# A change to a kernel

A Trainium2 kernel in raw Bass for eight cores. Each change is traced through the code before it is run; then its result is given, and at the end why.

## The inputs

From the reference program:

~~~python
D_MODEL = 4096
BATCH = 8
SEQ = 2048
DEPTH = 1
DEC_BATCH = 32
DEC_SEQ = 32
PAST_LEN = 2048
CHUNK = 64
GMLP_CHUNK = 128
D_A = D_MODEL // 2
G_A = 8
HEAD_DIM = 128
N_HEADS = D_MODEL // 256
N_KV_HEADS = N_HEADS // 4
ROT_DIM = HEAD_DIM // 4
N_IDX_HEADS = 16
IDX_DIM = 64
IDX_ROT = IDX_DIM // 4
TOPK_MAX = 256
QBLOCK = 64
ROPE_THETA = 500000.0
D_FF = 256 * ((8 * D_MODEL // 3 + 255) // 256)
CONV_WIDTH = 3
EPS = 1e-6
IN_SIZES = (D_A, D_A, N_HEADS * HEAD_DIM, N_KV_HEADS * HEAD_DIM, N_KV_HEADS * HEAD_DIM,
            N_IDX_HEADS * IDX_DIM, IDX_DIM, N_IDX_HEADS, D_MODEL, D_MODEL)
IN_COLS = sum(IN_SIZES)
kernel_name = "hybrid_gmlp_dsa_convffn_stream_step"
def setup_inputs(seed: int = 0) -> dict:
    key = jax.random.key(seed)
    ks = jax.random.split(key, 24)
    f32 = jnp.float32
    def nrm(k, shape, scale=1.0):
        return jax.random.normal(k, shape, f32) * scale
    return {
        "x_prompt": nrm(ks[0], (BATCH, SEQ, D_MODEL)),
        "x_sample": nrm(ks[1], (DEC_BATCH, DEC_SEQ, D_MODEL)),
        "cache_k": nrm(ks[2], (DEPTH, DEC_BATCH, PAST_LEN, N_KV_HEADS, HEAD_DIM)),
        "cache_v": nrm(ks[3], (DEPTH, DEC_BATCH, PAST_LEN, N_KV_HEADS, HEAD_DIM)),
        "cache_kidx": nrm(ks[4], (DEPTH, DEC_BATCH, PAST_LEN, IDX_DIM)),
        "state_ffn_conv": nrm(ks[5], (DEPTH, DEC_BATCH, CONV_WIDTH - 1, 2 * D_FF)),
        "norm_attn_g": 1.0 + nrm(ks[6], (DEPTH, D_MODEL), 0.02),
        "w_in": nrm(ks[7], (DEPTH, D_MODEL, IN_COLS), D_MODEL ** -0.5),
        "gmlp_norm_g": 1.0 + nrm(ks[8], (DEPTH, D_A), 0.02),
        "gmlp_ws": nrm(ks[9], (DEPTH, G_A, GMLP_CHUNK, GMLP_CHUNK), GMLP_CHUNK ** -0.5),
        "gmlp_b": nrm(ks[10], (DEPTH, G_A, GMLP_CHUNK), 0.02),
        "w_branch_a": nrm(ks[11], (DEPTH, D_A, D_MODEL), D_A ** -0.5),
        "w_branch_b": nrm(ks[12], (DEPTH, N_HEADS * HEAD_DIM, D_MODEL), (N_HEADS * HEAD_DIM) ** -0.5),
        "w_out": nrm(ks[13], (DEPTH, D_MODEL, D_MODEL), D_MODEL ** -0.5),
        "norm_ffn_g": 1.0 + nrm(ks[14], (DEPTH, D_MODEL), 0.02),
        "w_up": nrm(ks[15], (DEPTH, D_MODEL, 2 * D_FF), D_MODEL ** -0.5),
        "conv_w": nrm(ks[16], (DEPTH, CONV_WIDTH, 2 * D_FF), CONV_WIDTH ** -0.5),
        "conv_b": nrm(ks[17], (DEPTH, 2 * D_FF), 0.02),
        "w_down": nrm(ks[18], (DEPTH, D_FF, D_MODEL), D_FF ** -0.5),
        "norm_final_g": 1.0 + nrm(ks[19], (D_MODEL,), 0.02),
    }
~~~

## The kernel

This version passes the check below. Parts that the changes do not touch are left out, as marked.

~~~python
import numpy as np
import ml_dtypes
from contextlib import ExitStack
import concourse.bass as bass
import concourse.mybir as mybir
from concourse.bass_utils import run_bass_kernel_spmd
F32 = mybir.dt.float32
BF16 = mybir.dt.bfloat16
ALU = mybir.AluOpType
AF = mybir.ActivationFunctionType
AX = mybir.AxisListType
D = 4096
# ... lines 13 to 15 left out
NT = N // 128
# ... lines 17 to 31 left out
TOKG = [(0, 512), (512, 512), (1024, 512), (1536, 512), (2048, 128)]
# ... lines 33 to 57 left out
class Sem:
# ... lines 59 to 67 left out
    def tick(self, event):
        self.value += self.by
        assert event not in self.new, (self.name, event)
        self.new[event] = self.value
        return self.handle, self.by
    def at(self, event):
        if self.known is None:
            return self.handle, 1
        return self.handle, self.base + self.table[event]
    def has(self, event):
        return event in self.table
    def last(self):
        if self.known is None:
            return self.handle, 1
        return self.handle, self.base + max(self.table.values())
def build_program():
    counted = {}
    _build(counted)
    nc, _ = _build(counted)
    return nc
def _build(counted):
# ... lines 89 to 91 left out
    def sem(name, by=1, before=None):
        handle = before.handle if before is not None else st.enter_context(nc.semaphore(name))
        s = Sem(handle, name, by, counted, before)
        sems.append(s)
        return s
    def dsem(name, before=None):
# ... lines 98 to 142 left out
    hTd1 = dscr("hTd1", [2, 128, 32, 512], BF16)
# ... lines 144 to 154 left out
    banks = [nc.alloc_psum_tensor("bank%d" % i, [128, 512], F32) for i in range(8)]
    def bank16(i):
        return banks[i][:].bitcast(BF16)
# ... lines 158 to 166 left out
    QB = AR.alloc([32768], BF16)
    PG = AR.alloc([36864], BF16)
    WR = [AR.alloc([32, 128], BF16) for _ in range(4)]
    O_Q, O_P, O_G = base_mark, base_mark + 65536, base_mark + 131072
    O_W, O_M = O_G + 8192, AR.mark()
# ... lines 172 to 178 left out
    hq = [QB[:, 0:16384], QB[:, 16384:32768], PG[:, 0:16384], PG[:, 16384:32768], PG[:, 32768:36864]]
    hq = [a.rearrange("p (k n) -> p k n", k=32) for a in hq]
    def at(off, shape, dt):
        n = 1
        for s in shape:
            n *= s
        bpe = 2 if dt == BF16 else 4
        assert off % 4 == 0 and off + n * bpe <= ARENA_F32 * 4
        a = arena_t[:][:, off // 4:(off + n * bpe + 3) // 4]
        if dt == BF16:
            a = a.bitcast(BF16)
        a = a[:, 0:n]
        if len(shape) == 2:
            a = a.rearrange("p (a b) -> p a b", a=shape[0])
        elif len(shape) == 3:
            a = a.rearrange("p (a b c) -> p a b c", a=shape[0], b=shape[1])
        return a
    def hspot(t, k0, nk):
        g = min(t // 4, 4)
        c = (t - 4 * g) * 128
        return hq[g][:, k0:k0 + nk, c:c + 128]
    GH = [(0, 1), (2, 3, 4)]
# ... lines 201 to 239 left out
    def s1_sums_act(e, t):
        for p in range(8):
# ... lines 242 to 248 left out
            e.activation(out=banks[6 + p % 2][:, :], in_=xb(t, p // 4)[:, (p % 4) * 512:(p % 4) * 512 + 512], func=AF.Square,
                         accum_out=nst[:, t % 2, p:p + 1]).then_inc(*ss1_ok.tick((t, p)))
    def s1_root_act(e, t):
        e.wait_ge(*sum1_ok.at(t))
        e.activation(out=nst[:, t % 2, 9:10], in_=nst[:, t % 2, 8:9], func=AF.Sqrt, scale=1.0 / D, bias=EPS
# ... lines 254 to 262 left out
    def s1_rows_dve(e, t, p):
# ... lines 264 to 272 left out
        e.scalar_tensor_tensor(out=hb[p % 2], in0=xb(t, p // 2)[:, (p % 2) * 1024:(p % 2) * 1024 + 1024],
                               scalar=nst[:, t % 2, 10:11], in1=g_bc[:, p * 1024:(p + 1) * 1024], op0=ALU.mult, op1=ALU.mult
                               ).then_inc(*hb_ok.tick((t, p)))
    def s1_turned_dve(e, t, p):
        e.wait_ge(*tr1_ok.at((t, p)))
        e.tensor_copy(out=hspot(t, 8 * p, 8), in_=bank16(4 + p % 2).rearrange("p (a b) -> p a b", a=8)).then_inc(*ev1D.tick((t, p)))
    def s1_turned_act(e, t, p):
        e.wait_ge(*tr1_ok.at((t, p)))
        e.activation(out=hspot(t, 8 * p, 8), in_=bank16(4 + p % 2).rearrange("p (a b) -> p a b", a=8), func=AF.Copy
                     ).then_inc(*ev1A.tick((t, p)))
    def s1_turn_pe(e, t, p):
        e.wait_ge(*hb_ok.at((t, p)))
        own = (ev1A, ev1D)[p % 2]
        if p >= 2:
            e.wait_ge(*own.at((t, p - 2)))
        elif t:
            e.wait_ge(*own.at((t - 1, p + 2)))
        for j in range(8):
            tr = e.transpose(out=bank16(4 + p % 2)[:, j * 128:(j + 1) * 128], in_=hb[p % 2][:, j * 128:(j + 1) * 128],
# ... lines 292 to 331 left out
    hT_st, wsgd_st = dsem("hT_st"), dsem("wsgd_st")
# ... lines 333 to 346 left out
    def s2_mm_pe(e, u):
# ... lines 348 to 356 left out
        for kc in range(32):
            mm = e.matmul(banks[g % 4][:, 0:w], lhsT=hspot(t, kc, 1)[:, 0, :], rhs=TW[i % 3][:, kc, 0:w],
# ... lines 359 to 366 left out
    def s2_turn_pe(e, u):
# ... lines 368 to 371 left out
        for b in range(1 if tb[u[0]][0] == "kw" else 2):
            tr = e.transpose(out=bank16(4 + j % 2)[:, b * 128:(b + 1) * 128], in_=cb_of(u)[:, b * 128:(b + 1) * 128],
                             identity=identb)
        tr.then_inc(*tr2_ok.tick(u))
    def s2_act(e, u):
        i, t = u
        g, w, kind = no2[u], width2(u), tb[u[0]][0]
        bank = banks[g % 4]
# ... lines 380 to 385 left out
        if has_raw(u):
# ... lines 387 to 391 left out
            e.activation(out=raw_of(u)[:, 0:w], in_=bank[:, 0:w], func=AF.Copy).then_inc(*raw_ok.tick(u))
        if kind == "kw":
            e.wait_ge(*raw_ok.at(u))
            wi = raw_of(u)[:, 64:80]
            if t == 0:
                e.wait_ge(*cbv_st[0].last())
                e.wait_ge(*cbv_st[1].last())
            e.activation(out=wabs[:, t, :], in_=wi, func=AF.Abs, scale=WSC).then_inc(*wab_ok.tick(t))
# ... lines 400 to 404 left out
        if u == (7, NT - 1):
            e.wait_ge(*sum1_ok.at("va"))
            e.activation(out=rsva, in_=rsva, func=AF.Sqrt, scale=1.0 / DA, bias=EPS).then_inc(*sd1_ok.tick("va"))
# ... lines 408 to 415 left out
    def s2_rope_pool(e, u):
# ... lines 417 to 424 left out
        cos = tab[:, t, 0:half].unsqueeze(1).to_broadcast([128, nh, half])
        sin = tab[:, t, half:2 * half].unsqueeze(1).to_broadcast([128, nh, half])
# ... lines 427 to 432 left out
        e.tensor_tensor(out=tt[0], in0=x1, in1=cos, op=ALU.mult)
        e.tensor_tensor(out=tt[1], in0=x2_, in1=sin, op=ALU.mult)
        e.tensor_tensor(out=tt[2], in0=x2_, in1=cos, op=ALU.mult)
        e.tensor_tensor(out=tt[3], in0=x1, in1=sin, op=ALU.mult).then_inc(*rope_mul.tick(u))
# ... lines 437 to 439 left out
    def s2_cast_dve(e, u):
# ... lines 441 to 452 left out
        if kind == "va":
            e.wait_ge(*(raw_ok if has_raw(u) else sq2_ok).at(u))
            e.tensor_copy(out=cb_of(u), in_=banks[no2[u] % 4][:, 0:256]).then_inc(*cb_ok.tick(u))
            return
        e.wait_ge(*(raw_ok if kind == "v" else rope_ok).at(u))
        if kind == "kw":
            e.tensor_copy(out=cb_of(u)[:, 0:128].rearrange("p (a d) -> p a d", a=2),
                          in_=raw_of(u)[:, 0:64].unsqueeze(1).to_broadcast([128, 2, 64])).then_inc(*cb_ok.tick(u))
        elif kind == "qi":
# ... lines 462 to 464 left out
            e.tensor_tensor(out=cb_of(u).rearrange("p (h d) -> p h d", h=4), in0=raw_of(u).rearrange("p (h d) -> p h d", h=4),
                            in1=wabs[:, t, h0:h0 + 4].unsqueeze(2).to_broadcast([128, 4, 64]), op=ALU.mult
# ... lines 467 to 469 left out
    def s2_turned_dve(e, u):
# ... lines 471 to 475 left out
        e.tensor_copy(out=tst[j % 4][:, 0:nb, :], in_=bank16(4 + j % 2)[:, 0:nb * 128].rearrange("p (a b) -> p a b", a=nb)
# ... lines 477 to 495 left out
    def s2_turned_store_sp(e, u):
# ... lines 497 to 501 left out
        if kind == "kw":
            dst = kiTd[:, cols].unsqueeze(1)
# ... lines 504 to 591 left out
                tw_load(e, i + 2)
            elif i == NB - 2:
                e.wait_ge(*mm2.at((NB - 3, NT - 1)))
                ring_upto(e, 2)
            else:
                s3_early_pool(e)
            for t in range(NT):
                if i != 8:
                    s2_rope_pool(e, (i, t))
        e.wait_ge(*mm2.at((NB - 1, NT - 1)))
        ring_upto(e, 4)
    def s2_sp(e):
        s1_load(e, 0)
        e.dma_start(out=g_bc, in_=g_attn.partition_broadcast(128)).then_inc(*g_ld.tick(0))
        s1_load(e, 1)
        for t in range(NT + 1):
            if t + 2 < NT:
                s1_load(e, t + 2)
            if t:
                for i in range(2):
# ... lines 612 to 621 stand in the diff
                e.wait_ge(*wsg_ok.at(NT - 1))
                e.dma_start(out=wsgd[:, :], in_=wsg[:, NT - 1, :]).then_inc(*wsgd_st.tick(0))
            if units2[g] == (NB - 1, 3):
                s3_early_sp(e)
        for u in units2[-3:]:
            s2_turned_store_sp(e, u)
    units3 = [(c, g) for c in range(16) for g in range(5)]
    wT, wTs, bias_bc = at(O_M, [8, 128], F32), at(O_M + 4096, [8, 128], F32), at(O_M + 8192, [8, 128], F32)
    bias_row = at(O_M + 8192, [1024], F32)
    gncol = at(O_M + 12288, [16], F32)
    vp, gp = at(O_M + 12352, [256], F32), at(O_M + 13376, [256], F32)
    astg = [at(O_M + 14400, [512], BF16), at(O_M + 35840, [512], BF16)]
    vabc = [at(O_M + 29440, [NT, 128], BF16), at(O_M + 16384, [NT, 128], BF16)]
    wmr = [at(O_M + 20736, [NT, 128], BF16), at(O_M + 25088, [NT, 128], BF16)]
    st3 = at(O_M + 33792, [512], F32)
    w3_ld, wTs_ld, b3_ld, gnc_ld = dsem("w3_ld"), dsem("wTs_ld"), dsem("b3_ld"), dsem("gnc_ld")
    vabc_ld, vp_ld, vn_st = [dsem("vabc_ld%d" % i) for i in range(2)], dsem("vp_ld"), dsem("vn_st")
    a_st = [dsem("a_st%d" % i) for i in range(2)]
    wT_ok, wTs_zero, wmr_ok, mm3, mms3, st3_ok, a_ok, vn_ok = (sem("wT_ok"), sem("wTs_zero"), sem("wmr_ok"), sem("mm3"),
                                                               sem("mms3"), sem("st3_ok"), sem("a_ok"), sem("vn_ok"))
# ... lines 642 to 644 left out
    def vabc_load(e, c):
        if c == 0:
            for s in cbv_st + cb_st:
                e.wait_ge(*s.last())
        elif c == 1:
            e.wait_ge(*mm2.last())
            e.wait_ge(*tst_ok.last())
            for s in tst_st + raw_st:
                e.wait_ge(*s.last())
# ... lines 654 to 665 left out
    def s3_sp(e):
        vabc_load(e, 1)
        for k, (c, g) in enumerate(units3):
            tk0, ntk = TOKG[g]
# ... lines 670 to 684 left out
    def wmr_pool(e, q):
        if q >= 2:
            e.wait_ge(*mms3.at((2 * q - 3, 4)))
        else:
            e.wait_ge(*tst_ok.last())
            e.wait_ge(*rope_ok.last())
# ... lines 691 to 693 left out
            for s in tst_st + raw_st:
                e.wait_ge(*s.last())
        for t in range(NT):
            i = e.tensor_scalar(out=wmr[q % 2][:, t, :], in0=(wTs if t == NT - 1 else wT)[:, q, :], scalar1=rsva[:, t:t + 1],
                                scalar2=None, op0=ALU.mult)
# ... lines 699 to 705 left out
    def s3_u_pe(e, k):
        c, g = units3[k]
        ntk = TOKG[g][1]
# ... lines 709 to 712 left out
        elif k == 0:
            e.wait_ge(*raw_ok.last())
        for kc in range(32):
            mm = e.matmul(banks[k % 4][:, 0:ntk], lhsT=slot_at(("gm", c))[:, kc, :], rhs=hq[g][:, kc, :],
                          start=(kc == 0), stop=(kc == 31))
        mm.then_inc(*mm3.tick((c, g)))
    def s3_mix_pe(e, k):
# ... lines 720 to 722 left out
        elif k == 0:
            e.wait_ge(*tst_ok.last())
# ... lines 725 to 727 left out
        for j, t in enumerate(tiles_of(g)):
            mm = e.matmul(banks[4 + k % 4][:, j * 128:(j + 1) * 128], lhsT=vabc[c % 2][:, t, :], rhs=wmr[(c // 2) % 2][:, t, :],
# ... lines 730 to 737 left out
    def s3_dve(e):
# ... lines 739 to 742 left out
        for k, (c, g) in enumerate(units3):
            ntk = TOKG[g][1]
            if g < 4:
                sp_, bias = (banks[4 + k % 4][:, 0:512].rearrange("p (r i) -> p r i", r=4),
                             bias_bc[:, c // 2, :].unsqueeze(1).to_broadcast([128, 4, 128]))
                tmp3 = st3.rearrange("p (r i) -> p r i", r=4)
            else:
                sp_, bias = (banks[4 + k % 4][:, 0:128].rearrange("p (r i) -> p r i", r=4),
                             bias_bc[:, c // 2, 0:32].unsqueeze(1).to_broadcast([128, 4, 32]))
# ... lines 752 to 755 left out
            e.scalar_tensor_tensor(out=tmp3, in0=sp_, scalar=gncol[:, c:c + 1], in1=bias, op0=ALU.mult, op1=ALU.add
# ... lines 757 to 760 left out
            e.tensor_tensor(out=astg[k % 2][:, 0:ntk], in0=banks[k % 4][:, 0:ntk], in1=st3[:, 0:ntk], op=ALU.mult
                            ).then_inc(*a_ok.tick((c, g)))
            if c < 8 and g == 3:
                e.wait_ge(*vp_ld.at((c, 1)))
                e.scalar_tensor_tensor(out=vp, in0=vp, scalar=rsva[:, NT - 1:NT], in1=gp, op0=ALU.mult, op1=ALU.mult
# ... lines 766 to 768 left out
    TS = NT - 1
# ... lines 770 to 785 left out
    rtb = [at(O_P + 62848, [512], BF16), at(O_P + 63872, [512], BF16)]
    th = at(O_M + 28864, [512], F32)
    bo = [at(O_M + 30912 + 1024 * i, [4, 128], BF16) for i in range(2)]
    bTn = at(O_M + 32960, [512], BF16)
    gst = [at(O_M + 33984 + 1024 * i, [512], BF16) for i in range(3)]
    mxs = at(O_M + 37056, [2, 5], F32)
    nm, sm, rc, mx8 = (at(O_M + 37096, [4], F32), at(O_M + 37112, [8], F32), at(O_M + 37144, [2, 4], F32),
                       at(O_M + 37176, [8], F32))
    bTv = bTd.rearrange("(dc p) n -> p dc n", p=128)
    FB, LB, ZB, SB_, TB, OB = (0, 1), (2, 3), 4, 5, 6, 7
    def chunks4(t):
        if t == TS:
            return [(k0, 512) for k0 in range(0, PAST, 512)] + [(PAST, 32)]
        return [(k0, min(512, 128 * (t + 1) - k0)) for k0 in range(0, 128 * (t + 1), 512)]
    def pieces4(t):
        return 3 if t == TS else t // 8 + 1
    fill_units = [(0, c, g) for c in range(61) for g in GH[0]] + [(0, c, g) for g in GH[0] for c in range(61, 64)]
    fill_units += [(1, c, g) for g in GH[1] for c in range(2)] + [(1, c, g) for c in range(2, 64) for g in GH[1]]
    NF = 32 * len(fill_units)
    fill_first, fill_last = {}, {}
# ... lines 806 to 848 stand in the diff
                    for j in range(len(chunks4(t))):
# ... lines 850 to 861 stand in the diff
                        walk.append(("d",) + zs[zi - 1])
                    zi += 1
                    if zi == len(zs):
                        fill(ZGAP)
                        walk.append(("d",) + zs[-1])
                if h >= 1:
                    for r in range(pieces4(t)):
# ... lines 869 to 877 stand in the diff
                    walk.append(("V", t, h - 1))
                if h >= 2 and (h - 2) % 4 == 3:
# ... lines 880 to 888 stand in the diff
    lg_seq = [w[1:] for w in walk4 if w[0] == "L"]
    lg_no = {k: i for i, k in enumerate(lg_seq)}
    z_seq = [w[1:] for w in walk4 if w[0] == "z"]
    z_no = {k: i for i, k in enumerate(z_seq)}
    tr_seq = [w for w in walk4 if w[0] in ("T", "B")]
    tr_no = {k: i for i, k in enumerate(tr_seq)}
    pt_seq = [w[1:] for w in walk4 if w[0] == "T"]
    pt_no = {k: i for i, k in enumerate(pt_seq)}
    x_seq = [w[1:] for w in walk4 if w[0] == "X"]
    x_no = {k: i for i, k in enumerate(x_seq)}
    o_seq = [w[1:] for w in walk4 if w[0] == "O"]
    o_no = {k: i for i, k in enumerate(o_seq)}
    kv_ld = [dsem("kv_ld%d" % i) for i in range(4)]
    ki_ld, qi_ld, ks_ld = dsem("ki_ld"), dsem("qi_ld"), [dsem("ks_ld%d" % i) for i in range(4)]
    q_ld = [dsem("q_ld%d" % i) for i in range(4)]
    c4_ld, kis_ld, vns_ld, mbr_ld = dsem("c4_ld"), dsem("kis_ld"), dsem("vns_ld"), [dsem("mbr_ld%d" % i) for i in range(2)]
    hr_ld = [dsem("hr_ld%d" % i) for i in range(2)]
    bt_st, g_st = dsem("bt_st"), [dsem("g_st%d" % i) for i in range(3)]
    lg_ok, ttr_ok, nm_ok, x_ok, z4_ok, relu_ok, d_ok, s_ok = (sem("lg_ok"), sem("ttr_ok"), sem("nm_ok"), sem("x_ok"),
                                                              sem("z4_ok"), sem("relu_ok"), sem("d_ok"), sem("s_ok"))
    dg_ok, dgz_ok, tr4_ok, pt_ok, pv_ok, rc_ok, o_ok, bt_ok = (sem("dg_ok"), sem("dgz_ok"), sem("tr4_ok"), sem("pt_ok"),
                                                               sem("pv_ok"), sem("rc_ok"), sem("o_ok"), sem("bt_ok"))
    mx_ok, mr_ok, mask_ok, cut_ok, mb_ok, mmF, th_ok, sg_ok = (sem("mx_ok"), sem("mr_ok"), sem("mask_ok"), sem("cut_ok"),
                                                               sem("mb_ok"), sem("mmF"), sem("th_ok"), sem("sg_ok"))
    def gmlp_over(e):
        e.wait_ge(*mms3.last())
        for s in a_st + [vn_st]:
            e.wait_ge(*s.last())
    def units_ended(w):
        return [f for f in range(w[1] // 32, w[2] // 32)]
    def logits_pe(e, t, h, j):
        n = h % 4
        if j == 0:
            if t < TS and h % 4 == 0:
                e.wait_ge(*q_ld[h // 4].at(t))
            if t == TS:
                if h < 4:
                    e.wait_ge(*q_ld[h].at(t))
                if h == 0:
                    e.wait_ge(*c4_ld.last())
# ... lines 929 to 931 left out
        k0, w = chunks4(t)[j]
# ... lines 933 to 935 left out
        if t < TS:
            q_ap, k_ap = qT[h // 4][:, h % 4, :], KT[:, h // 4, k0:k0 + w]
        else:
            s = slice(32 * (h // 4), 32 * (h // 4) + 32)
            q_ap, k_ap = qT[n][:, h // 4, :], KT[:, n, k0:k0 + w] if j < 4 else kTs[:, n, s]
        e.matmul(banks[LB[i % 2]][:, 0:w], lhsT=q_ap, rhs=k_ap, start=True, stop=True).then_inc(*lg_ok.tick((t, h, j)))
    def score_pe(e, t, ci, i):
        z = z_no[(t, ci, i)]
        k0, w = chunks4(t)[ci]
# ... lines 945 to 950 left out
        if t == TS and i == 0 and ci == 4:
            e.wait_ge(*c4_ld.last())
        if z:
            e.wait_ge(*relu_ok.at(z_seq[z - 1]))
        if t < TS:
            r0 = 64 * (i % 2)
            q_ap, k_ap = qiT[r0:r0 + 64, i // 2, :], kiT[r0:r0 + 64, k0:k0 + w]
# ... lines 958 to 962 left out
        e.matmul(banks[ZB][:, 0:w], lhsT=q_ap, rhs=k_ap, start=True, stop=True).then_inc(*z4_ok.tick((t, ci, i)))
    def sum_pe(e, t, ci, i):
        w = chunks4(t)[ci][1]
        if ci == 0 and i == 0:
            e.wait_ge(*dg_ok.at(t))
        if i == 0 and (t, ci) > (2, 0):
            e.wait_ge(*s_ok.at((t, ci - 1) if ci else (t - 1, len(chunks4(t - 1)) - 1)))
        e.wait_ge(*relu_ok.at((t, ci, i)))
        e.matmul(banks[SB_][:, 0:w], lhsT=dg[:, i, :], rhs=rtb[z_no[(t, ci, i)] % 2][:, 0:w], start=(i == 0), stop=(i == 15)
                 ).then_inc(*d_ok.tick((t, ci, i)))
    def tr_free(e, k):
        i = tr_no[k]
        if i:
            p = tr_seq[i - 1]
            e.wait_ge(*(pt_ok.at(p[1:]) if p[0] == "T" else bt_ok.at(p[1:])))
    def weights_pe(e, t, h, r):
# ... lines 979 to 981 left out
        if t == TS and r == 2:
            tr = e.transpose(out=bank16(TB)[0:32, 0:128], in_=Pb[x_no[(t, h)] % 2][:, PAST:PAST + 32], identity=identb)
        else:
            for kt in range(8 * r, min(8 * r + 8, 16 if t == TS else t + 1)):
                tr = e.transpose(out=bank16(TB)[:, (kt % 8) * 128:(kt % 8) * 128 + 128], in_=Pb[x_no[(t, h)] % 2][:, kt * 128:(kt + 1) * 128],
                                 identity=identb)
        tr.then_inc(*tr4_ok.tick(("T", t, h, r)))
    def values_pe(e, t, h):
        n = h % 4 if t == TS else h // 4
        out = banks[OB][:, (h % 4) * 128:(h % 4) * 128 + 128]
        if h % 4 == 0 and (t, h) > (0, 0):
            e.wait_ge(*o_ok.at((t, h // 4 - 1) if h else (t - 1, 3)))
        last = 16 if t == TS else t
        if t == TS and h == 0:
            e.wait_ge(*vns_ld.at(3))
        for kt in range(last + 1):
# ... lines 998 to 1005 left out
            mm = e.matmul(out, lhsT=lhsT, rhs=rhs, start=(kt == 0), stop=(kt == last))
        mm.then_inc(*pv_ok.tick((t, h)))
    def turn_pe(e, t, n):
        tr_free(e, ("B", t, n))
        e.wait_ge(*o_ok.at((t, n)))
        for j in range(4):
            tr = e.transpose(out=bank16(TB)[:, j * 128:(j + 1) * 128], in_=bo[n % 2][:, j, :], identity=identb)
        tr.then_inc(*tr4_ok.tick(("B", t, n)))
    def gates_pe(e, m0, m1):
        for m in range(m0, m1):
            f, kc = m // 32, m % 32
            hb_, c, g = fill_units[f]
            tk0, ntk = TOKG[g]
# ... lines 1019 to 1027 left out
            src = hq[g - 2] if g in (2, 3) else hq[g]
            mm = e.matmul(banks[FB[f % 2]][:, 0:ntk], lhsT=slot_at(("f", hb_, c))[:, kc, :], rhs=src[:, kc, :],
# ... lines 1030 to 1032 left out
    def s4_pe(e):
        for w in walk4:
            if w[0] == "S" and w[1] == 0:
                e.wait_ge(*a_ok.last())
# ... lines 1037 to 1046 left out
            elif w[0] == "B":
                turn_pe(e, *w[1:])
            elif w[0] == "F":
                gates_pe(e, *w[1:])
    def relu_act(e, t, ci, i):
        z, w = z_no[(t, ci, i)], chunks4(t)[ci][1]
# ... lines 1053 to 1055 left out
        e.activation(out=rtb[z % 2][:, 0:w], in_=banks[ZB][:, 0:w], func=AF.Relu).then_inc(*relu_ok.tick((t, ci, i)))
    def score_act(e, t, ci):
        k0, w = chunks4(t)[ci]
        e.wait_ge(*d_ok.at((t, ci, 15)))
        if ci == 0 and t >= 4:
            e.wait_ge(*mask_ok.at(t - 2))
        e.activation(out=S2[t % 2][:, k0:k0 + w], in_=banks[SB_][:, 0:w], func=AF.Copy).then_inc(*s_ok.tick((t, ci)))
    def weights_act(e, t, h, r):
        p = pt_no[(t, h, r)]
        e.wait_ge(*tr4_ok.at(("T", t, h, r)))
        if p >= 3:
            e.wait_ge(*pv_ok.at(pt_seq[p - 3][0:2]))
        if t == TS and r == 2:
            out, src = PT[p % 3][0:32, 0, :], bank16(TB)[0:32, 0:128]
        else:
            nk = min(8, (16 if t == TS else t + 1) - 8 * r)
            out, src = PT[p % 3][:, 0:nk, :], bank16(TB)[:, 0:nk * 128].rearrange("p (a b) -> p a b", a=nk)
        e.activation(out=out, in_=src, func=AF.Copy).then_inc(*pt_ok.tick((t, h, r)))
    def exp_act(e, t, h):
        x = x_no[(t, h)]
        L = sum(w for _, w in chunks4(t))
        e.wait_ge(*nm_ok.at((t, h)))
        if x >= 8 and h % 4 == 0:
# ... lines 1079 to 1084 stand in the diff
        if f:
            e.wait_ge(*sg_ok.at(f - 1))
        e.activation(out=th[:, 0:ntk], in_=banks[FB[f % 2]][:, 0:ntk], func=AF.Tanh, scale=0.5).then_inc(*th_ok.tick(f))
    def s4_act(e):
        gmlp_over(e)
        for w in walk4:
            if w[0] == "z":
                relu_act(e, *w[1:])
            elif w[0] == "d" and w[3] == 15:
                score_act(e, w[1], w[2])
            elif w[0] == "T":
# ... lines 1096 to 1101 stand in the diff
    def logits_dve(e, t, h):
        x = x_no[(t, h)]
        m_ap = mbr[(h // 4) % 2] if t == TS else mb
        if t == TS and h % 4 == 0:
            e.wait_ge(*mbr_ld[(h // 4) % 2].at((h // 4, 3)))
        elif t < TS and h == 0:
            e.wait_ge(*mb_ok.at(t))
        if x >= 2:
            pt_, ph = x_seq[x - 2]
            e.wait_ge(*tr4_ok.at(("T", pt_, ph, pieces4(pt_) - 1)))
        cs = chunks4(t)
        for j, (k0, w) in enumerate(cs):
            i = lg_no[(t, h, j)]
            e.wait_ge(*lg_ok.at((t, h, j)))
            if j:
                e.wait_ge(*ttr_ok.at((t, h, j - 1)))
            e.tensor_tensor_reduce(out=Sh[x % 2][:, k0:k0 + w], in0=banks[LB[i % 2]][:, 0:w], in1=m_ap[:, k0:k0 + w], scale=1.0,
                                   scalar=mxs[:, h % 2, j - 1:j] if j else -3.0e38, op0=ALU.add, op1=ALU.max,
                                   accum_out=mxs[:, h % 2, j:j + 1]).then_inc(*ttr_ok.tick((t, h, j)))
        j = len(cs) - 1
        e.wait_ge(*ttr_ok.at((t, h, j)))
        e.tensor_scalar(out=nm[:, h % 4:h % 4 + 1], in0=mxs[:, h % 2, j:j + 1], scalar1=-SCALE, scalar2=None, op0=ALU.mult
                        ).then_inc(*nm_ok.tick((t, h)))
    def best_dve(e, t, r):
        S = S2[t % 2][:, 0:sum(w for _, w in chunks4(t))]
        if r == 0:
            e.wait_ge(*s_ok.at((t, len(chunks4(t)) - 1)))
            if t < TS:
                L = 128 * (t + 1)
                e.memset(S2[t % 2][0:64, L - 64:L], -3.0e30).then_inc(*cut_ok.tick(t))
                e.wait_ge(*cut_ok.at(t))
        else:
            e.wait_ge(*mr_ok.at((t, r - 1)))
        e.max(out=mx8, in_=S).then_inc(*mx_ok.tick((t, r)))
        e.wait_ge(*mx_ok.at((t, r)))
        e.match_replace(out=S, in_to_replace=mx8, in_values=S, imm_value=NEG).then_inc(*mr_ok.tick((t, r)))
    def mask_dve(e, t):
        L = sum(w for _, w in chunks4(t))
        e.wait_ge(*mr_ok.at((t, TOPK // 8 - 1)))
        e.tensor_scalar(out=mb[:, 0:L], in0=S2[t % 2][:, 0:L], scalar1=-5.0e29, scalar2=MNEG, op0=ALU.is_gt, op1=ALU.mult
                        ).then_inc(*mask_ok.tick(t))
# ... lines 1143 to 1166 stand in the diff
        e.wait_ge(*mask_ok.at(t))
        e.memset(mb[0:64, L - 64:L], MNEG).then_inc(*mb_ok.tick(t))
    def s4_dve(e):
        gmlp_over(e)
        no_mask_dve(e, 0)
        for w in walk4:
# ... lines 1173 to 1178 stand in the diff
                    best_dve(e, t + 1, 2 * h)
# ... lines 1180 to 1189 stand in the diff
        else:
            e.wait_ge(*d_ok.at((t - 1, len(chunks4(t - 1)) - 1, 15)))
        if t < TS:
            for h in range(16):
                i = e.tensor_scalar(out=dg[:, h, :], in0=identf, scalar1=wsg[:, t, h:h + 1], scalar2=None, op0=ALU.mult)
            i.then_inc(*dg_ok.tick(t))
            return
        e.memset(dg, 0.0).then_inc(*dgz_ok.tick(0))
        e.wait_ge(*dgz_ok.at(0))
        e.wait_ge(*c4_ld.last())
        for j in range(16):
            s = j // 4
            i = e.tensor_scalar(out=dg[:, j, 32 * s:32 * s + 32], in0=E32, scalar1=sgp[:, j:j + 1], scalar2=None, op0=ALU.mult)
        i.then_inc(*dg_ok.tick(t))
    def kis_pool(e, ci):
        if ci == 0:
            e.wait_ge(*z4_ok.at((TS - 1, len(chunks4(TS - 1)) - 1, 15)))
        else:
            e.wait_ge(*z4_ok.at((TS, ci - 1, 15)))
        for half in range(2):
            e.dma_start(out=kis[64 * half:64 * half + 64, :, :], in_=ckiT[:, :, ci * 512:(ci + 1) * 512]
                        ).then_inc(*kis_ld.tick((ci, half)))
    def caches_pool(e, s, n):
        e.wait_ge(*pv_ok.at((TS, 4 * s - 4 + n) if s else (TS - 1, 4 * n + 3)))
        e.dma_start(out=KT[:, n, :], in_=ckT[s, n]).then_inc(*ks_ld[n].tick((s, "k")))
        e.dma_start(out=V[:, n, :, :], in_=cvT[s, n].rearrange("p (k d) -> p k d", k=16)).then_inc(*ks_ld[n].tick((s, "v")))
    def gate_pool(e, f):
        ntk = TOKG[fill_units[f][2]][1]
# ... lines 1218 to 1220 left out
        e.tensor_scalar(out=gst[f % 3][:, 0:ntk], in0=th[:, 0:ntk], scalar1=0.5, scalar2=0.5, op0=ALU.mult, op1=ALU.add
                        ).then_inc(*sg_ok.tick(f))
    def s4_pool(e):
        ring_upto(e, slot_no[("f", 0, 0)] + 4)
        gmlp_over(e)
        for w in walk4:
# ... lines 1227 to 1234 left out
            elif w[0] == "F":
                for f in units_ended(w):
                    gate_pool(e, f)
                    hb_, c, g = fill_units[f]
                    if f == fill_last[hb_, c]:
                        ring_upto(e, slot_no[("f", hb_, c)] + 5)
    def q_load(e, t, n):
        if t:
            e.wait_ge(*lg_ok.at((t - 1, 4 * n + 3, len(chunks4(t - 1)) - 1)))
        e.dma_start(out=qT[n], in_=qTd[t, n]).then_inc(*q_ld[n].tick(t))
    def qi_load(e, t):
        if t > 2:
            e.wait_ge(*z4_ok.at((t - 1, len(chunks4(t - 1)) - 1, 15)))
        e.dma_start(out=qiT, in_=qiTd[t]).then_inc(*qi_ld.tick(t))
    def mbr_load(e, s):
        if s == 0:
            e.wait_ge(*mask_ok.at(TS))
        elif s >= 2:
            e.wait_ge(*nm_ok.at((TS, 4 * s - 5)))
        for j in range(4):
            e.dma_start(out=mbr[s % 2][32 * j:32 * j + 32, :], in_=mb[32 * s:32 * s + 32, :]).then_inc(*mbr_ld[s % 2].tick((s, j)))
    def out_store(e, t, n):
        e.wait_ge(*bt_ok.at((t, n)))
        if t < TS:
            dst = bTv[:, 4 * n:4 * n + 4, t * 128:(t + 1) * 128]
            e.dma_start(out=dst, in_=bTn.rearrange("p (a b) -> p a b", a=4)).then_inc(*bt_st.tick((t, n)))
        else:
            dst = bTv[:, 0:16, NP + 32 * n:NP + 32 * n + 32]
# ... lines 1263 to 1269 stand in the diff
        for g in range(4):
            e.dma_start(out=KT[:, :, 512 * g:512 * g + 512], in_=KTd[:, :, 512 * g:512 * g + 512].rearrange("n d c -> d n c")
                        ).then_inc(*kv_ld[g].tick("k"))
            e.dma_start(out=V[:, :, 4 * g:4 * g + 4, :], in_=Vd[:, :, 4 * g:4 * g + 4, :].rearrange("n p k d -> p n k d")
                        ).then_inc(*kv_ld[g].tick("v"))
            if g == 0:
                for n in range(4):
                    q_load(e, 0, n)
                e.dma_start(out=kiT, in_=kiTd[:, 0:NP]).then_inc(*ki_ld.tick(0))
                qi_load(e, 2)
        e.dma_start(out=kTs, in_=KTd[:, :, NP:N].rearrange("n d c -> d n c")).then_inc(*c4_ld.tick(0))
        e.dma_start(out=kiTs, in_=kiTd[:, NP:N]).then_inc(*c4_ld.tick(1))
        e.dma_start(out=E32, in_=c_e32[:, :]).then_inc(*c4_ld.tick(2))
        for j in range(4):
            e.dma_start(out=sgp[32 * j:32 * j + 32, :].rearrange("q (s g) -> q s g", s=4),
                        in_=wsgd.rearrange("(s q) (j g) -> j q s g", s=4, j=4)[j]).then_inc(*c4_ld.tick(3 + j))
        for w in walk4:
            if w[0] == "S" and w[1] == TS:
                mbr_load(e, 0)
                mbr_load(e, 1)
            elif w[0] == "d" and w[2:] == (len(chunks4(w[1])) - 1, 15):
# ... lines 1291 to 1302 left out
            elif w[0] == "B":
# ... lines 1304 to 1306 left out
            elif w[0] == "F":
                for f in units_ended(w):
                    gate_store(e, f)
    def gate_store(e, f):
        hb_, c, g = fill_units[f]
        tk0, ntk = TOKG[g]
# ... lines 1313 to 1315 left out
        if (hb_, c) == (0, 63):
            e.dma_start(out=hq[g], in_=hTd1[g]).then_inc(*hr_ld[g].tick(0))
    AR.reset(O_M)
    TH = [(0, 1024), (1024, 1152)]
    aT = [PG[:, 0:16 * n].rearrange("p (k n) -> p k n", k=16) for _, n in TH]
    bT = [PG[:, 16 * n:32 * n].rearrange("p (k n) -> p k n", k=16) for _, n in TH]
    hU = [hq[2], hq[3], hq[0], hq[1], hq[4]]
# ... lines 1323 to 1333 left out
    ga5 = [AR.alloc([512], BF16) for _ in range(2)]
    gb5 = [AR.alloc([512], BF16) for _ in range(2)]
    tA = [AR.alloc([512], F32) for _ in range(2)]
    tB = [AR.alloc([512], F32) for _ in range(2)]
    AR.reset(m_u)
    xs = [AR.alloc([512], F32) for _ in range(3)]
    sqt = [AR.alloc([512], F32) for _ in range(2)]
    hs = [AR.alloc([512], BF16) for _ in range(3)]
    AR.reset(m_u)
    zb = {k: [AR.alloc([516], F32) for _ in range(2)] for k in "gu"}
    cacc = {"g": AR.alloc([512], F32), "u": AR.alloc([512], F32)}
    ast = [AR.alloc([512], BF16) for _ in range(2)]
    assert AR.mark() <= O_ONES
    def y_of(h, g):
        return y_s if g == 4 else hq[g % 2]
# ... lines 1349 to 1370 left out
    def bank_at(k):
        return banks[use_no[k] % 8]
# ... lines 1373 to 1391 left out
    def take_bank(e, k):
# ... lines 1393 to 1395 left out
        return banks[i % 8]
# ... lines 1397 to 1426 left out
    def s5_inputs_sp(e, h):
# ... lines 1428 to 1430 left out
        else:
            e.wait_ge(*bt_st.last())
# ... lines 1433 to 1436 left out
    def s5_sp(e, h):
# ... lines 1438 to 1441 left out
        else:
            for s in g_st:
                e.wait_ge(*s.last())
        for j, (_, c, g) in enumerate(units5[h]):
            tk0, ntk = TOKG[g]
# ... lines 1447 to 1456 left out
    def s5_pool(e, h):
        for c in range(32):
            ring_upto(e, slot_no[("ab", h, c)] + 4)
            for j, u in enumerate(units5[h]):
                if u[1] != c:
                    continue
                ntk = TOKG[u[2]][1]
# ... lines 1464 to 1466 left out
    def s5_pe(e, h):
        for j, u in enumerate(units5[h]):
            _, c, g = u
            tk0, ntk = TOKG[g]
# ... lines 1471 to 1474 left out
            for half, x, k0 in (("a", aT[h], 0), ("b", bT[h], 16)):
# ... lines 1476 to 1478 left out
                for kc in range(16):
                    mm = e.matmul(bank[:, 0:ntk], lhsT=slot_at(sl)[:, k0 + kc, :], rhs=x[:, kc, o0:o0 + ntk],
# ... lines 1481 to 1484 left out
    def s5_dve(e, h):
        for j, u in enumerate(units5[h]):
            ntk, k = TOKG[u[2]][1], j % 2
# ... lines 1488 to 1491 left out
            e.tensor_tensor(out=tA[k][:, 0:ntk], in0=bank_at(("a",) + u)[:, 0:ntk], in1=ga5[k][:, 0:ntk], op=ALU.mult
# ... lines 1493 to 1495 left out
            e.tensor_tensor(out=tB[k][:, 0:ntk], in0=bank_at(("b",) + u)[:, 0:ntk], in1=gb5[k][:, 0:ntk], op=ALU.mult
# ... lines 1497 to 1499 left out
    def s6_sp(e, h):
# ... lines 1501 to 1508 left out
        for j, (_, c, g) in enumerate(units5[h]):
            tk0, ntk = TOKG[g]
# ... lines 1511 to 1518 left out
    def s6_store(e, h, j):
        _, c, g = u = units5[h][j]
        tk0, ntk = TOKG[g]
# ... lines 1522 to 1525 left out
    def h_load(e, g):
        tk0, ntk = TOKG[g]
# ... lines 1528 to 1530 left out
    def s6_pool(e, h):
        for c in range(32):
            ring_upto(e, slot_no[("o", h, c)] + 4)
            for j, u in enumerate(units5[h]):
                if u[1] != c:
                    continue
                tk0, ntk = TOKG[u[2]]
# ... lines 1538 to 1546 left out
    def s6_pe(e, h):
        for j, u in enumerate(units5[h]):
            _, c, g = u
            ntk = TOKG[g][1]
# ... lines 1551 to 1559 left out
    def s6_dve(e, h):
        for j, u in enumerate(units5[h]):
            ntk = TOKG[u[2]][1]
# ... lines 1563 to 1566 left out
    def s6_act(e, h):
        e.wait_ge(*gcol_ld.at(0))
        for j, u in enumerate(units5[h]):
            ntk = TOKG[u[2]][1]
# ... lines 1571 to 1576 left out
            e.activation(out=hs[j % 3][:, 0:ntk], in_=xs[j % 3][:, 0:ntk], func=AF.Copy, scale=gcol[:, u[1]:u[1] + 1]
                         ).then_inc(*hs_ok.tick(u))
    def rs_pe(e, h):
        for g in GH[h]:
            tk0, ntk = TOKG[g]
# ... lines 1582 to 1587 left out
    def rs_act(e, h):
        for g in GH[h]:
            tk0, ntk = TOKG[g]
            e.wait_ge(*mmr.at(("r", g)))
            e.activation(out=rs_bc[:, tk0:tk0 + ntk], in_=bank_at(("r", g))[:, 0:ntk], func=AF.Sqrt, scale=1.0 / D, bias=EPS
                         ).then_inc(*sdr_ok.tick(("r", g)))
    def rs_dve(e, h):
        for g in GH[h]:
            tk0, ntk = TOKG[g]
# ... lines 1597 to 1605 left out
    def s8_sp(e):
# ... lines 1607 to 1611 left out
        for u, (i, gi) in enumerate(units8):
            tk0, ntk = TOKG[gi]
# ... lines 1614 to 1618 left out
    def s8_pool(e):
        clear6(e)
        for i in range(nblk8):
# ... lines 1622 to 1624 left out
            for gi in range(5):
                u = 5 * i + gi
                ntk = TOKG[gi][1]
# ... lines 1628 to 1658 left out
                e.tensor_tensor(out=ast[u % 2][:, 0:ntk], in0=cacc["g"][:, 0:ntk], in1=cacc["u"][:, 0:ntk], op=ALU.mult
# ... lines 1660 to 1664 left out
        e.wait_ge(*zl_ok.last())
        e.dma_start(out=o_cst.rearrange("p (a b) -> p a b", a=NCH), in_=Zl).then_inc(*zl_st.tick(0))
    def s8_pe(e):
        for u, (i, gi) in enumerate(units8):
            ntk = TOKG[gi][1]
# ... lines 1670 to 1681 left out
    def s8_act(e):
        e.wait_ge(*par_ld.at(0))
        for u, (i, gi) in enumerate(units8):
            ntk = TOKG[gi][1]
            for k, ch in (("g", i), ("u", nblk8 + i)):
# ... lines 1687 to 1695 left out
                e.activation(out=cout, in_=zin, func=AF.Identity, scale=par[:, ch, 10:11], bias=par[:, ch, 11:12]
# ... lines 1697 to 1701 left out
    def s8_scale(e, u):
        i, gi = units8[u]
        tk0, ntk = TOKG[gi]
        for k in "gu":
# ... lines 1706 to 1721 left out
            e.tensor_tensor(out=out, in0=src, in1=r, op=ALU.mult).then_inc(*z_ok.tick((k, u)))
    def s8_dve(e):
        clear6(e)
        e.wait_ge(*par_ld.at(0))
        for u, (i, gi) in enumerate(units8):
            ntk = TOKG[gi][1]
            s8_scale(e, u)
            for k, ch in (("g", i), ("u", nblk8 + i)):
# ... lines 1730 to 1737 left out
                e.scalar_tensor_tensor(out=out, in0=tap1, scalar=par[:, ch, 9:10], in1=out, op0=ALU.mult, op1=ALU.add
                                       ).then_inc(*c1_ok.tick((u, k)))
                e.wait_ge(*c1_ok.at((u, k)))
                e.scalar_tensor_tensor(out=out, in0=tap0, scalar=par[:, ch, 8:9], in1=out, op0=ALU.mult, op1=ALU.add
# ... lines 1742 to 1757 left out
    acT = [[piece(RC[q], OC[q], [k1 - k0, n], BF16) for q, (k0, k1) in enumerate(KQ9)] for _, n in TB9]
# ... lines 1759 to 1772 left out
    xs9_ld = [dsem("xs9_ld%d" % i, s) for i, s in enumerate(cbv_st + [hT_st, wsgd_st])]
# ... lines 1774 to 1781 left out
    def up_done(e):
        e.wait_ge(*act_ok.last())
        e.wait_ge(*zl_st.at(0))
        for s in act_st:
            e.wait_ge(*s.last())
    dw_next = [0]
    def dw_upto(e, n_end):
        for n in range(dw_next[0], min(n_end, 5 * len(pairs9))):
            (b, p), q = pairs9[n // 5], n % 5
            k0, k1 = KQ9[q]
            if n == 0:
                e.wait_ge(*wdc_st.last())
# ... lines 1794 to 1798 left out
            e.dma_start(out=dw[n % 3][:, 0:k1 - k0, :], in_=wdc[p][:, k0 * 256:k1 * 256].rearrange("p (k c) -> p k c", c=256)
                        ).then_inc(*dw_ld[n % 3].tick(n))
        dw_next[0] = max(dw_next[0], min(n_end, 5 * len(pairs9)))
    def ac_load(e, b, q):
        tb0, ntb = TB9[b]
        k0, k1 = KQ9[q]
# ... lines 1805 to 1815 left out
        e.dma_start(out=acT[b][q][:, 0:k1 - k0, :], in_=actT.rearrange("(k p) n -> p k n", p=128)[:, k0:k1, tb0:tb0 + ntb]
                    ).then_inc(*ac_ld[q].tick(b))
    def xs9_load(e, u):
# ... lines 1819 to 1822 left out
        if i == 0:
            e.wait_ge(*mm8.last())
# ... lines 1825 to 1856 left out
    def s9_sp(e):
# ... lines 1858 to 1880 left out
        for s in yt_st + [tail_st]:
            e.wait_ge(*s.last())
# ... lines 1883 to 1900 left out
    def s9_pe(e):
        for k, (b, p) in enumerate(pairs9):
            us = units9[(b, p)]
            for q, (k0, k1) in enumerate(KQ9):
# ... lines 1905 to 1908 left out
                for u in us:
# ... lines 1910 to 1912 left out
                    for kc in range(k0, k1):
                        mm = e.matmul(bank[:, 0:w], lhsT=dw[n % 3][:, kc - k0, ci * 128:(ci + 1) * 128],
                                      rhs=acT[b][q][:, kc - k0, o:o + w], start=(kc == 0), stop=(kc == 85))
                    if q == 4:
                        mm.then_inc(*mm9.tick(u))
                    elif u == us[-1]:
# ... lines 1919 to 1927 left out
    def rf_act(e, b):
        for s, (o, n) in enumerate(SUB9[b]):
# ... lines 1930 to 1932 left out
            e.activation(out=rsb[:, o:o + n], in_=bank_at(("f", b, s))[:, 0:n], func=AF.Sqrt, scale=1.0 / D, bias=EPS
# ... lines 1934 to 1952 left out
    def s9_dve(e):
        e.wait_ge(*gfin_ld.at(0))
        for b, p in pairs9:
# ... lines 1956 to 1965 left out
            for c in final_of(b, p):
# ... lines 1967 to 1970 left out
                e.scalar_tensor_tensor(out=yt[i % 2], in0=yt[i % 2], scalar=gfin[:, c:c + 1], in1=rsb, op0=ALU.mult, op1=ALU.mult
# ... lines 1972 to 1974 left out
        for c in range(32):
            e.scalar_tensor_tensor(out=x3k[c], in0=x3k[c], scalar=gfin[:, c:c + 1], in1=rsb[:, 0:512], op0=ALU.mult, op1=ALU.mult
# ... lines 1977 to 2006 left out
    def back_pe(e):
        e.wait_ge(*sg_ok.last())
        e.wait_ge(*bt_ok.last())
# ... lines 2010 to 2015 left out
    with nc.Block() as block:
        @block.tensor
        def _(pe):
# ... lines 2019 to 2024 left out
        def _(act):
# ... lines 2026 to 2029 left out
        def _(dve):
# ... lines 2031 to 2036 left out
        def _(pool):
# ... lines 2038 to 2042 left out
        def _(sp):
# ... lines 2044 to 2066 left out
def make_in_maps(inp, cores=range(8)):
# ... lines 2068 to 2090 left out
    for c in cores:
# ... lines 2092 to 2101 left out
        maps.append(m)
# ... lines 2103 to 2127 left out
~~~

## The check

Each version is built for the chip and then run in the instruction-level simulator with its race detector on. The run must end, and the outputs must be finite and agree with the reference within bounds. A version can fail by a data race, a semaphore race, a deadlock, NaN or inf, wrong values, a read of memory that it has not written, or a refusal by the build. The simulator fills memory that was never written with NaN and refuses most reads of bytes that still belong to an earlier tile.

## Change 1, to the kernel above

~~~diff
--- before.py
+++ after.py
@@ -612,10 +612,11 @@
                     s2_row_stores_sp(e, (i, t - 1))
         e.dma_start(out=csq, in_=c_csq.rearrange("(t p) c -> p t c", p=128)).then_inc(*cs_ld.tick(0))
         e.dma_start(out=csi, in_=c_csi.rearrange("(t p) c -> p t c", p=128)).then_inc(*cs_ld.tick(1))
-        for g in (2, 3):
-            e.dma_start(out=hTd1[g - 2], in_=hq[g]).then_inc(*hT_st.tick(g))
         for g in range(2 * NT, len(units2)):
             s2_row_stores_sp(e, units2[g])
+            if g < 2 * NT + 32 and g % 2:
+                n, k0 = (g - 2 * NT) // 16, 4 * ((g - 2 * NT) % 16 // 2)
+                e.dma_start(out=hTd1[n, :, k0:k0 + 4, :], in_=hq[2 + n][:, k0:k0 + 4, :]).then_inc(*hT_st.tick((n, k0)))
             if has_turn(units2[g - 3]):
                 s2_turned_store_sp(e, units2[g - 3])
             if units2[g] == (8, NT - 1):
@@ -806,43 +807,47 @@
     for f, (hb_, c, g) in enumerate(fill_units):
         fill_first.setdefault((hb_, c), f)
         fill_last[hb_, c] = f
-    LGAP, ZGAP, TGAP = 4, 5, 7
+    LGAP, ZGAP, TGAP, KGAP, HEAD, END = 0.9, 1.1, 1.6, 8.0, 17.0, 26.0
+    F_US = [TOKG[g][1] / 2370 for _, _, g in fill_units]
     def others_us(t):
-        us = 16 * (sum(0.22 + w / 760 for _, w in chunks4(t)) + 0.3) + 6.0
+        us = 16 * (sum(0.22 + w / 760 for _, w in chunks4(t)) + 0.3) + 2.0
         if 2 <= t + 1 <= TS:
             us += 32 * (0.5 + 2 * sum(w for _, w in chunks4(t + 1)) / 960)
-        return 190.0 if t == TS else us
+        return 215.0 if t == TS else us
     def pe_us(t):
-        us = 16 * sum(w for _, w in chunks4(t)) * 3 / 2370
+        us = 16 * sum(w for _, w in chunks4(t)) * 3.6 / 2370
         if t + 2 <= TS:
             us += 32 * sum(w for _, w in chunks4(t + 2)) / 2370
         return us
     def fixed(t):
         nz = 16 * len(chunks4(t + 2)) if t + 2 <= TS else 0
         own = LGAP * max(0, len(chunks4(t)) - 2) + TGAP * (pieces4(t) - 1)
-        return 16 * own + ZGAP * (nz + 1) + 8 + (80 if t + 2 == TS else 0)
+        return 16 * own + ZGAP * (nz + 1) + 2.0 + (5 * KGAP if t + 2 == TS else 0)
     def shares():
         lo, hi = 0.0, 50.0
         for _ in range(60):
             mid = (lo + hi) / 2
-            m = [max(fixed(t) + 34, (mid * others_us(t) - pe_us(t)) / 0.216) for t in range(NT)]
-            if sum(m) > NF - 128:
+            m = [max(fixed(t) + 8.0, mid * others_us(t) - pe_us(t)) for t in range(NT)]
+            if sum(m) > 32 * sum(F_US) - HEAD - END:
                 hi = mid
             else:
                 lo = mid
-        return [int(x) for x in m]
+        return m
     def make_walk():
-        walk, at_f = [], [0]
-        def fill(n):
-            n = min(n, NF - at_f[0])
-            if n > 0:
-                walk.append(("F", at_f[0], at_f[0] + n))
-                at_f[0] += n
-        fill(80)
+        walk, at_f, due = [], [0], [0.0]
+        def fill(us):
+            due[0] += us
+            m = at_f[0]
+            while m < NF and due[0] > F_US[m // 32] / 2:
+                due[0] -= F_US[m // 32]
+                m += 1
+            if m > at_f[0]:
+                walk.append(("F", at_f[0], m))
+                at_f[0] = m
+        fill(HEAD)
         for t, m in enumerate(shares()):
             zs = [(t + 2, ci, i) for ci in range(len(chunks4(t + 2))) for i in range(16)] if t + 2 <= TS else []
             part, zi = (m - fixed(t)) / 34.0, 0
-            due = 0.0
             walk.append(("S", t))
             for h in range(17):
                 if h < 16:
@@ -850,12 +855,10 @@
                         if j >= 2:
                             fill(LGAP)
                         walk.append(("L", t, h, j))
-                due += part
-                fill(int(due))
-                due -= int(due)
+                fill(part)
                 while h >= 1 and zi < len(zs) * h // 15 and zi < len(zs):
                     if zs[zi][2] == 0 and t + 2 == TS:
-                        fill(16)
+                        fill(KGAP)
                     fill(ZGAP)
                     walk.append(("z",) + zs[zi])
                     if zi:
@@ -869,9 +872,7 @@
                         if r:
                             fill(TGAP)
                         walk.append(("T", t, h - 1, r))
-                due += part
-                fill(int(due))
-                due -= int(due)
+                fill(part)
                 if h < 16:
                     walk.append(("X", t, h))
                 if h >= 1:
@@ -880,9 +881,9 @@
                     walk.append(("B", t, (h - 2) // 4))
                 if h >= 1 and (h - 1) % 4 == 3:
                     walk.append(("O", t, (h - 1) // 4))
-            fill(8)
+            fill(2.0)
             walk.append(("B", t, 3))
-        fill(NF)
+        fill(10000.0)
         return walk
     walk4 = make_walk()
     assert walk4[-1][0] == "F" and walk4[-1][2] == NF
@@ -1079,6 +1080,22 @@
             e.wait_ge(*o_ok.at(o_seq[x // 4 - 2]))
         e.activation(out=Pb[x % 2][:, 0:L], in_=Sh[x % 2][:, 0:L], func=AF.Exp, scale=SCALE, bias=nm[:, h % 4:h % 4 + 1],
                      accum_out=sm[:, h % 8:h % 8 + 1]).then_inc(*x_ok.tick((t, h)))
+    def out_act(e, t, n):
+        o = o_no[(t, n)]
+        e.wait_ge(*rc_ok.at((t, n)))
+        e.wait_ge(*pv_ok.at((t, 4 * n + 3)))
+        if o >= 2:
+            e.wait_ge(*tr4_ok.at(("B",) + o_seq[o - 2]))
+        for j in range(4):
+            i = e.activation(out=bo[n % 2][:, j, :], in_=banks[OB][:, j * 128:(j + 1) * 128], func=AF.Copy,
+                             scale=rc[:, n % 2, j:j + 1])
+        i.then_inc(*o_ok.tick((t, n)))
+    def turned_act(e, t, n):
+        o = o_no[(t, n)]
+        e.wait_ge(*tr4_ok.at(("B", t, n)))
+        if o:
+            e.wait_ge(*bt_st.at(o_seq[o - 1]))
+        e.activation(out=bTn, in_=bank16(TB)[:, 0:512], func=AF.Copy).then_inc(*bt_ok.tick((t, n)))
     def gate_act(e, f):
         ntk = TOKG[fill_units[f][2]][1]
         e.wait_ge(*mmF.at(f))
@@ -1096,6 +1113,10 @@
                 weights_act(e, *w[1:])
             elif w[0] == "X":
                 exp_act(e, *w[1:])
+            elif w[0] == "O":
+                out_act(e, *w[1:])
+            elif w[0] == "B":
+                turned_act(e, *w[1:])
             elif w[0] == "F":
                 for f in units_ended(w):
                     gate_act(e, f)
@@ -1143,24 +1164,12 @@
         if t < TS:
             e.wait_ge(*mask_ok.at(t))
             e.memset(mb[0:64, L - 64:L], MNEG).then_inc(*mb_ok.tick(t))
-    def out_dve(e, t, n):
+    def sums_dve(e, t, n):
         o = o_no[(t, n)]
         e.wait_ge(*x_ok.at((t, 4 * n + 3)))
         if o >= 2:
             e.wait_ge(*o_ok.at(o_seq[o - 2]))
         e.reciprocal(out=rc[:, n % 2, :], in_=sm[:, 4 * (n % 2):4 * (n % 2) + 4]).then_inc(*rc_ok.tick((t, n)))
-        e.wait_ge(*pv_ok.at((t, 4 * n + 3)))
-        e.wait_ge(*rc_ok.at((t, n)))
-        if o >= 2:
-            e.wait_ge(*tr4_ok.at(("B",) + o_seq[o - 2]))
-        e.tensor_tensor(out=bo[n % 2], in0=banks[OB][:, :].rearrange("p (a b) -> p a b", a=4),
-                        in1=rc[:, n % 2, :].unsqueeze(2).to_broadcast([128, 4, 128]), op=ALU.mult).then_inc(*o_ok.tick((t, n)))
-    def turned_dve(e, t, n):
-        o = o_no[(t, n)]
-        e.wait_ge(*tr4_ok.at(("B", t, n)))
-        if o:
-            e.wait_ge(*bt_st.at(o_seq[o - 1]))
-        e.tensor_copy(out=bTn, in_=bank16(TB)[:, 0:512]).then_inc(*bt_ok.tick((t, n)))
     def no_mask_dve(e, t):
         L = 128 * (t + 1)
         e.memset(mb[:, 0:L], 0.0).then_inc(*mask_ok.tick(t))
@@ -1173,6 +1182,10 @@
             if w[0] == "L" and w[3] == 0:
                 t, h = w[1:3]
                 logits_dve(e, t, h)
+                if h in (4, 8, 12):
+                    sums_dve(e, t, h // 4 - 1)
+                elif h == 0 and t:
+                    sums_dve(e, t - 1, 3)
                 if (t, h) == (0, 15):
                     no_mask_dve(e, 1)
                 if 2 <= t + 1 <= TS:
@@ -1180,10 +1193,7 @@
                     best_dve(e, t + 1, 2 * h + 1)
                     if h == 15:
                         mask_dve(e, t + 1)
-            elif w[0] == "O":
-                out_dve(e, *w[1:])
-            elif w[0] == "B":
-                turned_dve(e, *w[1:])
+        sums_dve(e, TS, 3)
     def diag_pool(e, t):
         if t == 2:
             e.wait_ge(*wsg_ok.at(NT - 1))
@@ -1263,7 +1273,7 @@
             e.dma_start(out=dst, in_=bTn.rearrange("p (a b) -> p a b", a=16)).then_inc(*bt_st.tick((t, n)))
     def s4_sp(e):
         gmlp_over(e)
-        e.wait_ge(*hT_st.at(3))
+        e.wait_ge(*hT_st.last())
         for s in tst_st + cb_st:
             e.wait_ge(*s.last())
         e.wait_ge(*wsgd_st.at(0))
~~~

### Trace

1. The diff, in order.
- `s2_sp`: two whole stores `hTd1[g - 2]` ← `hq[g]` become 16 stores of four k-rows each, ticking `hT_st` under `(n, k0)`.
- Walk constants: gaps become microseconds, with `F_US` per unit; `others_us`, `pe_us`, `fixed` and `shares` change.
- `make_walk`: `fill` takes microseconds and carries `due`; only the lengths of "F" entries change.
- New `out_act` and `turned_act` (banks `OB` and `TB`, buffers `bo`, `bTn`, semaphores `o_ok`, `bt_ok`), dispatched in `s4_act` at "O" and "B".
- `out_dve` becomes `sums_dve` (the reciprocal only, `rc_ok`); `turned_dve` is removed.
- `s4_dve`: `sums_dve` is called after `logits_dve` for h in 4, 8, 12, and for h = 0 of the next t; one more call follows the walk. The "O" and "B" branches go.
- `s4_sp`: `hT_st.at(3)` becomes `hT_st.last()`.

2. Do the split stores cover hTd1? `TOKG` sums to 2176 tokens, so NT = 17 and 2·NT = 34. The condition takes odd g from 35 to 65. At g = 35: n = 0, k0 = 0. At g = 49: offset 15, k0 = 28, n = 0. At g = 51: n = 1, k0 = 0. At g = 65: n = 1, k0 = 28. That is 2 × 8 pieces of 4 rows, all 32 rows of both halves, each key once, so the assertion in `tick` holds. The shape `[128, 4, 512]` agrees on both sides. `s4_sp` waits on the last value, 256 increments if each counts 16; as all pieces tick the one semaphore, the full total needs every piece landed.

3. Does `fill` still hand out every F index? `m` starts at `at_f[0]`, stops at `NF`, and appends `(at_f[0], m)` without gaps. The unit cost for 512 columns is 512/2370 = 0.216 us. `HEAD` = 17 gives about 79 matmuls. `fill(10000.0)` drains the remainder, and `END` reserves 26 us for it, so the closing assertion about the last "F" is expected to hold. The order of the other entries is untouched.

4. Are the new ScalarE operands legal? `out_act` reads `banks[OB]` in PSUM as fp32, writes bf16 into SBUF, and takes `rc[:, n % 2, j:j + 1]` as a per-partition scale. The Trainium skill's ScalarE page allows scale as a `[128,1]` pointer operand and PSUM input. `turned_act` copies bf16 out of PSUM, which is allowed for reads. Four activations run in order and the last ticks `o_ok`; the Trainium skill gives ScalarE a strict FIFO queue. The counts stay one per (t, n).

5. Are the buffers guarded? `bo[n % 2]` is rewritten after `tr4_ok.at(("B",) + o_seq[o - 2])`. `OB` is rewritten by `values_pe` only after `o_ok`, at h % 4 == 0. `TB` is freed through `bt_ok` in `tr_free`. `bTn` waits on `bt_st` of the previous store. `rc[n % 2]` is rewritten after `o_ok.at(o_seq[o - 2])`, and `out_act` waits on `rc_ok` before reading, so `o_ok` also implies that the reciprocal has read `sm`. `exp_act` at h % 4 == 0 and x ≥ 8 waits on `o_ok.at(o_seq[x // 4 - 2])`; for (t, 4) that is (t − 1, 3), the previous reader of columns 4 to 7. No unguarded access appears.

6. Does each `rc_ok` arrive before the engines need it? The walk for one t at h = 4 is L(t,4), T(t,3), X(t,4), V(t,3), O(t,0); at h = 5 come L(t,5), T(t,4), X(t,5), V(t,4), B(t,0). DVE runs `logits_dve(t, 4)` on `lg_ok` of L(t,4), which PE issues before B(t,0), and then `sums_dve(t, 0)` on `x_ok.at((t, 3))`, an ACT step before O(t,0). So `rc_ok(t,0)` becomes available while ACT waits at O(t,0), PE's V(t,4) and B(t,0) can then proceed. The groups n = 1 (h = 8) and n = 2 (h = 12) follow the same pattern.

7. What about n = 3? At h = 16 there is no "L", since `if h < 16` guards it. The tail of t = 0 is T(0,15), V(0,15), O(0,3), F, B(0,3), and then S(1), perhaps fills, L(1,0). The B comes from `walk.append(("B", t, 3))` after the h loop and inside the t loop.
- `s4_pe` runs the walk in order: at B(0,3), `turn_pe` executes `e.wait_ge(*o_ok.at((t, n)))` with (0, 3), which is the fourth `o_ok`.
- That tick comes only from `out_act(0, 3)` on ACT, which begins with `e.wait_ge(*rc_ok.at((t, n)))`.
- `rc_ok(0, 3)` ticks only in `sums_dve(e, t - 1, 3)`, called under `elif h == 0 and t` with t = 1.
- That call stands after `logits_dve(e, 1, 0)` in DVE's program, whose loop executes `e.wait_ge(*lg_ok.at((t, h, j)))` for (1, 0, 0).
- `lg_ok(1, 0, 0)` ticks only in `logits_pe(1, 0, 0)`, behind B(0,3) on PE's stream.

8. Can some earlier increment meet that `lg_ok` wait? For t = 0 `chunks4(0)` is `[(0, 128)]`, one chunk, so the 16 heads give 16 ticks; (1, 0, 0) is tick 17. PE has issued 16 when it stops at B(0,3). `o_ok` stands at 3 (n = 0, 1, 2), where 4 is needed, and `rc_ok` stands at 3 likewise. Could ACT get past O(0,3)? Its wait is a plain one in program order, so no. Does PE emit the L of t = 1 before B(0,3)? `make_walk` appends S and L of the next t only in the next trip. The cycle is PE → ACT → DVE → PE.

9. Did the removed block break this cycle before? `out_dve` ran at the "O" entry, so DVE computed the reciprocal and ticked `o_ok` before reaching L(t + 1, 0). Moving the n = 3 reciprocal behind the next tile's logits makes the difference. The same cycle would recur for each later t below TS; the final `sums_dve(e, TS, 3)` after the walk is itself free of it.

10. Weighing: the stores, operands and guards of steps 2 to 5 close, as do the n = 0 to 2 groups. The cycle in step 7 needs no particular timing; it holds at the first tile boundary on every schedule. No race found would be met earlier. The forecast is a deadlock in stage 4, with PE waiting at the transposes of (0, 3), ACT on `rc_ok` and DVE on `lg_ok`.

Verdict before the run: it deadlocks (chance of passing: 3 in 100).

### Result

The version deadlocked.

~~~text
DeadlockException: Deadlock detected!
simulate(): machine quiescent with 5 timeline(s) still parked — deadlock:
  Core 0: DVE waits for PE, PE waits for ACT, ACT waits for DVE.
  Core 0: DVE is stuck at I-109519 (EventSemaphore, just before kernel.py:1139): lg_ok (Sem195) is 16 and must be >= 17. PE I-19451 (Matmult, kernel.py:942) would add 1, but comes 7 instructions after I-19444, where PE is stuck; 703 more instructions would add to it.
  Core 0: PE is stuck at I-19444 (EventSemaphore, just before kernel.py:1013): o_ok (Sem209) is 3 and must be >= 4. ACT I-96255 (Activation, kernel.py:1090) would add 1, but comes 6 instructions after I-96249, where ACT is stuck; 64 more instructions would add to it.
  Core 0: ACT is stuck at I-96249 (EventSemaphore, just before kernel.py:1090): rc_ok (Sem208) is 3 and must be >= 4. DVE I-109525 (Reciprocal, kernel.py:1172) would add 1, but comes 7 instructions after I-109519, where DVE is stuck; 64 more instructions would add to it.
  Core 0: PL is stuck at I-128175 (EventSemaphore, just before kernel.py:1231): th_ok (Sem217) is 6 and must be >= 7. ACT I-96264 (Activation, kernel.py:1104) would add 1, but comes 15 instructions after I-96249, where ACT is stuck; 313 more instructions would add to it.
  Core 0: SP is stuck at I-138357 (EventSemaphore, just before kernel.py:1270): bt_ok (Sem210) is 3 and must be >= 4. ACT I-96258 (Activation, kernel.py:1098) would add 1, but comes 9 instructions after I-96249, where ACT is stuck; 64 more instructions would add to it.
~~~

## Trying a fix

Step 7 found it: `lg_ok` at 16 of 17 is DVE's wait, `o_ok` 3 of 4 PE's, `rc_ok` 3 of 4 ACT's. The `elif h == 0 and t` call must precede the next tile's logits; the walk's "O" entry of group 3 serves every tile, TS included.

~~~diff
--- before.py
+++ after.py
@@ -1185,6 +1185,4 @@
                 if h in (4, 8, 12):
                     sums_dve(e, t, h // 4 - 1)
-                elif h == 0 and t:
-                    sums_dve(e, t - 1, 3)
                 if (t, h) == (0, 15):
                     no_mask_dve(e, 1)
@@ -1194,5 +1192,6 @@
                     if h == 15:
                         mask_dve(e, t + 1)
-        sums_dve(e, TS, 3)
+            elif w[0] == "O" and w[2] == 3:
+                sums_dve(e, *w[1:])
     def diag_pool(e, t):
         if t == 2:
~~~

At O(t, 3) DVE needs only `x_ok` of head 15 and the `o_ok` of group 1, both ahead on ACT, so `rc_ok` arrives before any wait on the next tile's `lg_ok`. Each reciprocal is still issued once, so no count changes. The remaining risk is a fault hidden behind the first tile boundary: the stores in the left-out lines, or later reuse of buffers that ACT now writes. A pass is likely. Chance of passing: 84 in 100.

The patched version passed the check.

The run confirms that the patch clears the stop and that no second fault shows in the simulator; the patched version was not run on a chip. The patch cures the fault and keeps ScalarE's part. It gives up the last reciprocal's place behind the next tile's logits. "must precede" holds for this walk; `make_walk` could instead put "O" and "B" of group 3 behind those logits.

## Why change 1 failed

A wait blocks everything behind it on its engine's queue, so a tick may not stand behind a wait that needs that same tick, directly or through other engines. Before the change `out_dve` issued the reciprocal at the "O" entry, ahead of the next tile's logits. The Trainium skill's architecture page says that each engine has its own instruction stream and synchronizes only through semaphores, so a chip would hang too (not run).

The trace in hindsight. The forecast was right. Step 7 decided it, with step 8's count, and the values in the message bear out both. One link of step 7 rested on left-out lines, since the "L" branch of `s4_pe` is not printed; the message confirms it by placing the PE instruction at kernel.py:942 behind PE's stop. The patched version leaves the split stores of `hTd1`, `out_act`, `turned_act` and their guards as they were, so for the simulator its pass supports steps 2, 4 and 5, and the groups n = 0 to 2 of step 6. Step 9's recurrence for later t was not run, since the failing run stopped at the first boundary. The trace named no second fault, and the pass showed none.

To carry over. When part of a step moves to another place in one engine's stream, follow the waits around all the engines from its new place, across loop boundaries too: here the last group's reciprocal went behind the next tile's logits, which PE issues only after the turn that needs that reciprocal.
